# Interleaved column order for the matmul moving operands with matching PSUM read-out, and a reordered first-unit prologue on three engines

A Trainium2 kernel in raw Bass, reviewed for correctness before it was run.

## The reference

~~~python
import jax, jax.numpy as jnp
from jax import lax
import numpy as np
D_MODEL = 2048
BATCH = 1
SEQ = 256
DEPTH = 2
MIX_WIDTH = D_MODEL
HEAD_DIM = 128
ATTN_WIDTH = MIX_WIDTH // 2
N_HEADS = ATTN_WIDTH // HEAD_DIM
POOL_WIDTH = MIX_WIDTH - ATTN_WIDTH
POOL_WINDOWS = (2, 4, 8, 16)
N_POOL_GROUPS = len(POOL_WINDOWS)
POOL_GROUP = POOL_WIDTH // N_POOL_GROUPS
IN_WIDTH = 3 * ATTN_WIDTH + POOL_WIDTH
DILATED_CONFIGS = ((128, 1), (512, 4), (2048, 16))
Q_BLOCK = 64
ROPE_DIM = HEAD_DIM // 4
ROPE_THETA = 500000.0
D_FF = 4 * D_MODEL
EPS = 1e-6
NEG_BIG = -1e30
kernel_name = "hybrid_dilated_attn_multiscale_pool_encoder"
def rms_norm(x, g):
    xf = x.astype(jnp.float32)
    y = xf * lax.rsqrt(jnp.mean(xf * xf, axis=-1, keepdims=True) + EPS)
    return (y * g.astype(jnp.float32)).astype(x.dtype)
def partial_rope(x, positions):
    half = ROPE_DIM // 2
    inv_freq = jnp.power(ROPE_THETA, -jnp.arange(0, ROPE_DIM, 2, dtype=jnp.float32) / ROPE_DIM)
    ang = positions.astype(jnp.float32)[..., None] * inv_freq
    cos = jnp.cos(ang)[:, :, None, :]
    sin = jnp.sin(ang)[:, :, None, :]
    xr = x[..., :ROPE_DIM].astype(jnp.float32)
    x1, x2 = xr[..., :half], xr[..., half:]
    rot = jnp.concatenate([x1 * cos - x2 * sin, x2 * cos + x1 * sin], axis=-1)
    return jnp.concatenate([rot.astype(x.dtype), x[..., ROPE_DIM:]], axis=-1)
def dilated_window_attention(q, k, v, window, dilation):
    B, S, H, Dh = q.shape
    half = window // (2 * dilation)
    L = S // dilation
    nb = -(-L // Q_BLOCK)
    Lp = nb * Q_BLOCK
    kw = Q_BLOCK + 2 * half
    def to_sub(t):
        t = t.reshape(B, L, dilation, H, Dh).transpose(0, 2, 3, 1, 4)
        return jnp.pad(t, ((0, 0), (0, 0), (0, 0), (0, Lp - L), (0, 0)))
    qs, ks, vs = to_sub(q), to_sub(k), to_sub(v)
    qb = qs.reshape(B, dilation, H, nb, Q_BLOCK, Dh) * (Dh ** -0.5)
    pad = ((0, 0), (0, 0), (0, 0), (half, half), (0, 0))
    idx = jnp.arange(nb)[:, None] * Q_BLOCK + jnp.arange(kw)[None, :]
    kb = jnp.take(jnp.pad(ks, pad), idx, axis=3)
    vb = jnp.take(jnp.pad(vs, pad), idx, axis=3)
    s = jnp.einsum('brhnqd,brhnkd->brhnqk', qb, kb).astype(jnp.float32)
    key_pos = idx - half
    q_pos = jnp.arange(nb)[:, None] * Q_BLOCK + jnp.arange(Q_BLOCK)[None, :]
    rel = key_pos[:, None, :] - q_pos[:, :, None]
    valid = (jnp.abs(rel) <= half) & (key_pos[:, None, :] >= 0) & (key_pos[:, None, :] < L)
    s = jnp.where(valid, s, NEG_BIG)
    m = jnp.max(s, axis=-1, keepdims=True)
    p = jnp.exp(s - m)
    den = jnp.sum(p, axis=-1, keepdims=True)
    o = jnp.einsum('brhnqk,brhnkd->brhnqd', p.astype(vb.dtype), vb).astype(jnp.float32) / den
    lse = (m + jnp.log(den))[..., 0]
    o = o.reshape(B, dilation, H, Lp, Dh)[:, :, :, :L].transpose(0, 3, 1, 2, 4).reshape(B, S, H, Dh)
    lse = lse.reshape(B, dilation, H, Lp)[:, :, :, :L].transpose(0, 3, 1, 2).reshape(B, S, H)
    return o, lse
def dilated_mixture_attention(q, k, v):
    outs, lses = [], []
    for window, dilation in DILATED_CONFIGS:
        o, lse = dilated_window_attention(q, k, v, window, dilation)
        outs.append(o)
        lses.append(lse)
    w = jax.nn.softmax(jnp.stack(lses, axis=0), axis=0)
    out = jnp.sum(w[..., None] * jnp.stack(outs, axis=0), axis=0)
    return out.astype(q.dtype)
def multiscale_pool(u, w_pool, pool_scale):
    B, S, _ = u.shape
    uf = u.reshape(B, S, N_POOL_GROUPS, POOL_GROUP).astype(jnp.float32)
    c = jnp.pad(jnp.cumsum(uf, axis=1), ((0, 0), (1, 0), (0, 0), (0, 0)))
    pos = jnp.arange(S)
    outs = []
    for g, win in enumerate(POOL_WINDOWS):
        lo = jnp.clip(pos - win // 2, 0, S)
        hi = jnp.clip(pos + win // 2, 0, S)
        cnt = (hi - lo).astype(jnp.float32)[None, :, None]
        mean = (c[:, hi, g] - c[:, lo, g]) / cnt
        outs.append(mean - uf[:, :, g])
    pooled = jnp.stack(outs, axis=2).astype(u.dtype)
    y = jnp.einsum('bsgc,gcd->bsgd', pooled, w_pool)
    return y.reshape(B, S, POOL_WIDTH) * pool_scale
def hybrid_layer(x, positions, g_mix_pre, w_in, g_attn_out, w_pool, pool_scale, g_pool_out,
                 w_out, g_mix_post, g_ffn_pre, w_up, w_down, g_ffn_post):
    B, S, _ = x.shape
    h = rms_norm(x, g_mix_pre)
    proj = h @ w_in
    q = proj[..., :ATTN_WIDTH].reshape(B, S, N_HEADS, HEAD_DIM)
    k = proj[..., ATTN_WIDTH:2 * ATTN_WIDTH].reshape(B, S, N_HEADS, HEAD_DIM)
    v = proj[..., 2 * ATTN_WIDTH:3 * ATTN_WIDTH].reshape(B, S, N_HEADS, HEAD_DIM)
    u = proj[..., 3 * ATTN_WIDTH:]
    q = partial_rope(q, positions)
    k = partial_rope(k, positions)
    attn = dilated_mixture_attention(q, k, v).reshape(B, S, ATTN_WIDTH)
    pool = multiscale_pool(u, w_pool, pool_scale)
    mixed = jnp.concatenate([rms_norm(attn, g_attn_out), rms_norm(pool, g_pool_out)], axis=-1) @ w_out
    x = x + rms_norm(mixed, g_mix_post)
    f = jnp.square(jax.nn.relu(rms_norm(x, g_ffn_pre) @ w_up)) @ w_down
    return x + rms_norm(f, g_ffn_post)
def setup_inputs(seed: int = 0) -> dict:
    key = jax.random.key(seed)
    ks = jax.random.split(key, 16)
    f32 = jnp.float32
    def gain(k, n):
        return 1.0 + 0.05 * jax.random.normal(k, (DEPTH, n), f32)
    x = jax.random.normal(ks[0], (BATCH, SEQ, D_MODEL), f32)
    positions = jnp.broadcast_to(jnp.arange(SEQ, dtype=jnp.int32), (BATCH, SEQ))
    return {
        "x": x,
        "positions": positions,
        "g_mix_pre": gain(ks[1], D_MODEL),
        "w_in": jax.random.normal(ks[2], (DEPTH, D_MODEL, IN_WIDTH), f32) * D_MODEL ** -0.5,
        "g_attn_out": gain(ks[3], ATTN_WIDTH),
        "w_pool": jax.random.normal(ks[4], (DEPTH, N_POOL_GROUPS, POOL_GROUP, POOL_GROUP), f32) * POOL_GROUP ** -0.5,
        "pool_scale": 1.0 + 0.1 * jax.random.normal(ks[5], (DEPTH, POOL_WIDTH), f32),
        "g_pool_out": gain(ks[6], POOL_WIDTH),
        "w_out": jax.random.normal(ks[7], (DEPTH, MIX_WIDTH, D_MODEL), f32) * MIX_WIDTH ** -0.5,
        "g_mix_post": gain(ks[8], D_MODEL),
        "g_ffn_pre": gain(ks[9], D_MODEL),
        "w_up": jax.random.normal(ks[10], (DEPTH, D_MODEL, D_FF), f32) * D_MODEL ** -0.5,
        "w_down": jax.random.normal(ks[11], (DEPTH, D_FF, D_MODEL), f32) * D_FF ** -0.5,
        "g_ffn_post": gain(ks[12], D_MODEL),
    }
def reference(x, positions, g_mix_pre, w_in, g_attn_out, w_pool, pool_scale, g_pool_out,
              w_out, g_mix_post, g_ffn_pre, w_up, w_down, g_ffn_post):
    for l in range(DEPTH):
        x = hybrid_layer(x, positions, g_mix_pre[l], w_in[l], g_attn_out[l], w_pool[l],
                         pool_scale[l], g_pool_out[l], w_out[l], g_mix_post[l], g_ffn_pre[l],
                         w_up[l], w_down[l], g_ffn_post[l])
    return x
_drawn_inputs = setup_inputs
def setup_inputs(seed=0):
    import zlib
    import numpy as np
    out = dict(_drawn_inputs(seed))
    spreads = {}
    factors = {}
    for name, (base, spread) in spreads.items():
        noise = np.random.default_rng([zlib.crc32(name.encode()), seed]).standard_normal(out[name].shape)
        drawn = base * np.exp(spread * noise) if base else spread * noise
        out[name] = __import__('jax').numpy.asarray(drawn.astype(out[name].dtype))
    for name, factor in factors.items():
        out[name] = (out[name] * factor).astype(out[name].dtype)
    return out
~~~

## The kernel before

This version passed the check below.

Parts that the change does not touch are left out, as marked.

~~~python
import numpy as np
import concourse.bass as bass
from concourse import mybir
F32 = mybir.dt.float32
F32R = mybir.dt.float32r
I32 = mybir.dt.int32
ALU = mybir.AluOpType
ACT = mybir.ActivationFunctionType
AX = mybir.AxisListType
P = 128
D = 2048
SEQ = 256
DEPTH = 2
T = SEQ // P
HALF_W = D // 2
HEADS = HALF_W // 128
WINDOWS = (2, 4, 8, 16)
GROUP = HALF_W // len(WINDOWS)
D_FF = 4 * D
ROPE = 32
THETA = 500000.0
EPS = 1e-6
NEG_BIG = -1e30
CH = 512
KT = D // P
PAIRS = 4
FF_GROUPS = D_FF // D
UNITS_A = 8
CHUNKS = D // CH
HU_B1 = 2 * UNITS_A
HU_B2 = HU_B1 + CHUNKS
HU_F = HU_B2 + CHUNKS
HU_GROUP = 4 * CHUNKS
HU_LAYER = HU_F + FF_GROUPS * HU_GROUP
ACC_B1 = UNITS_A
ACC_B2 = ACC_B1 + CHUNKS
ACC_F = ACC_B2 + CHUNKS
ACC_LAYER = ACC_F + FF_GROUPS * 2 * CHUNKS
TB_QK = 4
TB_H2 = 12
TB_F = 16
TB_LAYER = TB_F + 1
XG_O = 0
XG_LAYER = 4
SQ_B2 = 4
SQ_H2 = 12
SQ_F = 20
SQ_LAYER = 28
RS_X1, RS_P, RS_A, RS_POST1, RS_X2, RS_POST2 = 0, 2, 3, 4, 6, 8
RS_LAYER = 10
COL_X1, COL_P, COL_A, COL_POST1, COL_X2, COL_POST2 = 0, 2, 4, 6, 8, 10
G_MIX, G_FFN, G_ATTN, G_POOL, G_SCALE, G_LAYER = 0, 16, 32, 40, 48, 56
# ... lines 53 to 58 left out
POST_LAYER = 14
POST_SLOT = {(1, 0, 3): 0, (1, 1, 2): 1, (1, 1, 3): 0, (0, 0, 3): 0, (0, 1, 3): 1}
LAST_LAYER = 2
EDGE = max(WINDOWS) // 2
RING = 2 * PAIRS
RAW = PAIRS
XG_SLOTS = 2
T_INIT = POST_LAYER // 2
# ... lines 67 to 69 left out
def build(nc, x_in, positions, g_mix_pre, w_in, g_attn_out, w_pool, pool_scale, g_pool_out,
# ... lines 71 to 145 left out
    acc_pair = [nc.alloc_psum_tensor(f"acc_pair{t}", [P, 2, CH], F32) for t in range(T)]
    acc_bank = [pair[:, 0, :] for pair in acc_pair]
    s_bank = [pair[:, 1, :] for pair in acc_pair]
    t_bank = [nc.alloc_psum_tensor(f"t_bank{n}", [P, CH], F32) for n in range(2)]
    o_bank = nc.alloc_psum_tensor("o_bank", [P, CH], F32)
    ssa_bank = nc.alloc_psum_tensor("ssa_bank", [P, CH], F32)
# ... lines 152 to 182 left out
    rope_step = sem("rope_step")
    s_done, score_ready, max_ready = sem("s_done"), sem("score_ready"), sem("max_ready")
    exp_done, rden_ready, prob_ready = sem("exp_done"), sem("rden_ready"), sem("prob_ready")
    o_done, o_squared, o_summed = sem("o_done"), sem("o_squared"), sem("o_summed")
    ssa_done = sem("ssa_done")
    def h_cols(t):
        return slice(t * P, (t + 1) * P)
    def c_cols(c):
        return slice(c * CH, (c + 1) * CH)
    ld = bass.ds
    def f_out(dst, u, t):
        return dst[:, ld(u * 4, 4), h_cols(t)]
    def f_part(dst, u, b):
        return dst[:, ld(u * 4 + 2 * b, 2), :]
    def h_pair(l, h, i):
        return 2 * (l * 16 + h * 8 + i)
    def result_stands(eng, t, result, hu):
        if t == 0:
            eng.wait_ge(acc_done, result + 1)
        else:
            eng.wait_ge(w_used, RING + PAIRS * hu + PAIRS)
    with nc.Block() as block:
        @block.sync
        def _(sp):
            x_rows = x_in[0].rearrange("(t p) d -> t p d", p=P)
            def load_x(t, c):
                sp.dma_start(x[:, t, c_cols(c)], x_rows[t][:, c_cols(c)]
                             ).then_inc(x_loaded[t * CHUNKS + c], 16)
            def load_half(w, l, row, col, hu, which=range(PAIRS)):
                for p in which:
                    sp.wait_ge(lo_made, hu * PAIRS + p + 1)
                    src = w[ld(l, 1), ld(row + p * 2 * P, 2 * P), ld(col, CH)]
                    sp.dma_start(raw[:, p, :].rearrange("p (k c) -> p k c", k=2),
                                 src.rearrange("a (k p) c -> p (a k) c", p=P)
                                 ).then_inc(raw_loaded[p], 16)
            def load_unit(w, l, row, col, hu):
                load_half(w, l, row, col, hu)
                load_half(w, l, row + HALF_W, col, hu + 1)
# ... lines 221 to 278 left out
            for t in range(T):
                for c in range(CHUNKS):
                    sp.wait_ge(x_ready, 16 * DEPTH + t * CHUNKS + c + 1)
                    sp.dma_start(out_rows[t][:, c_cols(c)], x[:, t, c_cols(c)]).then_inc(stored, 16)
            sp.wait_ge(stored, 16 * T * CHUNKS)
        @block.tensor
        def _(pe):
            def pair(t, p, hu, half, hi, lo, k0, bank, first, last, result):
                slot = half * PAIRS + p
                begin, end = first and p == 0, last and p == PAIRS - 1
                if begin:
                    pe.wait_ge(acc_free[t], result + 1)
                if t == 0:
                    pe.wait_ge(lo_made, hu * PAIRS + p + 1 + RAW)
                for k in range(2):
                    kt = k0 + 2 * p + k
                    xh, xl = hi[:, kt, h_cols(t)], lo[:, kt, h_cols(t)]
                    wh = w_hi[:, slot, c_cols(k)]
                    wl = w_lo[:, slot, c_cols(k)]
                    pe.matmul(bank[:, :], xh, wh, start=begin and k == 0, stop=False)
                    pe.matmul(bank[:, :], xh, wl, start=False, stop=False)
                    mm = pe.matmul(bank[:, :], xl, wh, start=False, stop=end and k == 1)
                if t == 1:
                    mm.then_inc(w_used, 1)
                elif end:
                    mm.then_inc(acc_done, 1)
            def unit(hu, result, hi, lo, before=None):
                for n in range(4):
                    t, half = n // 2, n % 2
                    for p in range(PAIRS):
                        if before is not None:
                            before(n, p)
                        pair(t, p, hu + half, half, hi, lo, 8 * half, acc_bank[t],
                             half == 0, half == 1, result)
            def turned_unit(hu, result, before=None):
                runs = (("high", (0, 1)), ("low", (0, 1, 2, 3)), ("high", (2, 3, 4, 5)),
                        ("low", (4, 5, 6, 7)), ("high", (6, 7)))
                for b in range(2):
                    pe.wait_ge(acc_free[b], result + 1)
                    reached = 0
                    for part, slots in runs:
                        for slot in slots:
                            half, p = slot // PAIRS, slot % PAIRS
                            again = slot < reached
                            if not again:
                                reached = slot + 1
                                if before is not None:
                                    before(2 * b + half, p)
                                if b == 0:
                                    pe.wait_ge(lo_made, (hu + half) * PAIRS + p + 1 + RAW)
                            for m in range(2):
                                for k in range(2):
                                    col = k * CH + (2 * b + m) * P
                                    x_both = h_both[:, 2 * slot + k, :, :]
                                    if part == "high":
                                        mm = pe.matmul(acc_pair[b][:, m, :],
                                                       w_hi[:, slot, col:col + P],
                                                       x_both.rearrange("p s n -> p (s n)"),
                                                       start=(slot, k) == (0, 0),
                                                       stop=(slot, k) == (7, 1))
                                    else:
                                        mm = pe.matmul(acc_pair[b][:, m, 0:SEQ],
                                                       w_lo[:, slot, col:col + P],
                                                       x_both[:, 0, :], start=False, stop=False)
                            if b == 1 and again:
                                mm.then_inc(w_used, 1)
                    if b == 0:
                        mm.then_inc(acc_done, 1)
            def h_turns(l, h, which):
                for i in which:
                    t, c = i // CHUNKS, i % CHUNKS
                    pe.wait_ge(x_ready, l * 16 + 8 * h + i + 1)
                    if i >= 2:
                        pe.wait_ge(h_lo_made, h_pair(l, h, i - 1))
                    for j in range(4):
                        tr = pe.transpose(t_bank[i % 2][:, h_cols(j)],
                                          x[:, t, c * CH + j * P:c * CH + (j + 1) * P],
                                          ident[:, :])
                    tr.then_inc(tb_done[i % 2], 1)
# ... lines 358 to 374 left out
            pe.transpose(s_bank[0][:, 0:2 * KT], rows_mix[:, :], ident[0:2 * KT, 0:2 * KT]
                         ).then_inc(gains_turned, 1)
            def x_turn(t, c):
                pe.wait_ge(x_loaded[t * CHUNKS + c], 16)
                if c == 1:
# ... lines 380 to 382 left out
                for j in range(4):
                    tr = pe.transpose(t_bank[t][:, h_cols(j)],
                                      x[:, t, c * CH + j * P:c * CH + (j + 1) * P], ident[:, :])
                tr.then_inc(tb_done[t], 1)
            def others_turn():
                pe.wait_ge(others_loaded, 16 * 4)
                pe.transpose(s_bank[1][:, 0:5 * KT], rows_others[:, :], ident[0:5 * KT, 0:5 * KT]
                             ).then_inc(gains_turned, 1)
            def first_slot(t, k):
                mm = pe.matmul(acc_bank[t][:, :], h_f[:, t, k, :], raw[:, 0, c_cols(k)],
                               start=k == 0, stop=False)
                if (t, k) == (1, 1):
                    mm.then_inc(raw_used, 1)
            def first_pair(t, s):
                half, p = s // PAIRS, s % PAIRS
                pe.wait_ge(h_lo_made, 2 * (2 * (s // 2) + t) + s % 2 + 1)
                pair(t, p, half, half, h_hi, h_lo, 8 * half, acc_bank[t], False, s == RING - 1, 0)
            x_turn(0, 0)
            idle_turns(6)
            for t in range(T):
                pe.wait_ge(acc_free[t], 1)
            pe.wait_ge(raw_loaded[0], 16)
            pe.wait_ge(h_f_ready, 1)
            first_slot(0, 0)
            x_turn(1, 0)
            first_slot(0, 1)
            pe.wait_ge(h_f_ready, 2)
            first_slot(1, 0)
            first_slot(1, 1)
            pe.sem_inc(w_used, 1)
            first_pair(0, 1)
            x_turn(0, 1)
            first_pair(1, 1)
            x_turn(1, 1)
            for c in range(1, CHUNKS):
                if c == 3:
                    others_turn()
                for t in range(T):
                    first_pair(t, 2 * c)
                    first_pair(t, 2 * c + 1)
                    if c < CHUNKS - 1:
                        x_turn(t, c + 1)
            for l in range(DEPTH):
                hu0 = l * HU_LAYER
# ... lines 427 to 430 left out
                def spread_rstd(n, p):
                    if (n, p) == (0, 2):
                        pe.wait_ge(rstd_ready, T + l * RS_LAYER + RS_X1 + T)
                        for t in range(T):
                            mm = pe.matmul(o_bank[:, h_cols(t)],
                                           rstd[:, COL_X1 + t:COL_X1 + t + 1].to_broadcast([P, P]),
                                           ident[:, :], start=True, stop=True)
                        mm.then_inc(row_done, 1)
                turned_unit(hu0 + 2, a0 + 1)
                turned_unit(hu0 + 4, a0 + 2, spread_rstd)
                with pe.Fori(3, 6) as u:
                    unit(hu0 + u * 2, a0 + u, h_hi, h_lo)
                def pool_out(g):
# ... lines 444 to 446 left out
                    for m in range(2):
                        for ct in range(2):
                            mm = pe.matmul(s_bank[g % 2][:, m * SEQ:(m + 1) * SEQ],
                                           w_pool_s[:, 2 * g + ct, m * P:(m + 1) * P],
                                           pooled_t[:, 2 * g + ct, :], start=ct == 0, stop=ct == 1)
                    mm.then_inc(y_done, 1)
                def sum_y():
                    pe.wait_ge(y_summed, l * 4 + 4)
                    for t in range(T):
                        for m in range(2):
                            mm = pe.matmul(ssa_bank[:, T + t:T + t + 1],
                                           y_sum[:, m * SEQ + t * P:m * SEQ + (t + 1) * P],
                                           ones[:, :], start=m == 0, stop=m == 1)
                    mm.then_inc(ssy_done, 1)
                def turn_qk(c):
                    if c == 0:
# ... lines 463 to 473 left out
                def scores(c):
                    for e in range(2):
# ... lines 476 to 480 left out
                        for t in range(T):
                            mm = pe.matmul(s_bank[e][:, t * SEQ:(t + 1) * SEQ],
                                           qk_t[:, e, h_cols(t)], qk_t[:, e, SEQ:2 * SEQ],
                                           start=True, stop=True)
                        mm.then_inc(s_done, 1)
                def turn_probs(c):
                    for e in range(2):
# ... lines 488 to 495 left out
                def mix_values(c):
# ... lines 497 to 502 left out
                    for e in range(2):
                        h = 2 * c + e
                        pe.wait_ge(tb_free[e], l * 8 + 2 * c + 2)
                        for kt in range(T):
                            mm = pe.matmul(o_bank[:, e * SEQ:(e + 1) * SEQ],
                                           proj[:, 6 + h // 4, kt, h_cols(h % 4)],
                                           probs_t[:, e, kt, :], start=kt == 0, stop=kt == 1)
                    mm.then_inc(o_done, 1)
                def with_v0(n, p):
                    if (n, p) == (0, 2):
# ... lines 513 to 541 left out
                for c0 in range(0, CHUNKS, 2):
                    for t in range(T):
                        for c in (c0, c0 + 1):
                            for p in range(PAIRS):
# ... lines 546 to 552 left out
                                if (c, t, p) == (0, 0, 0):
                                    pe.wait_ge(o_summed, l * 4 + 4)
                                    for tt in range(T):
                                        for e in range(2):
                                            o = e * SEQ + tt * P
                                            mm = pe.matmul(ssa_bank[:, tt:tt + 1],
                                                           o_sqsum[:, o:o + P], ones[:, :],
                                                           start=e == 0, stop=e == 1)
                                    mm.then_inc(ssa_done, 1)
                                if (c, t, p) == (2, 1, 3):
                                    h_turns(l, 1, (0, 1))
# ... lines 564 to 605 left out
        def _(act):
            def split_hi(hu, half, which=range(PAIRS)):
                for p in which:
                    act.wait_ge(raw_loaded[p], hu * 16 + 16)
                    act.wait_ge(w_used, hu * PAIRS + p + 1)
                    act.copy(w_hi[:, half * PAIRS + p, :], raw[:, p, :]).then_inc(hi_made, 1)
            def h_hi_pair(bank, g, dst):
                for n in range(2):
                    for j in (2 * n, 2 * n + 1):
                        hi = act.mul(dst[:, j, :], bank[:, h_cols(j)],
                                     gain[:, g + j:g + j + 1])
                    hi.then_inc(h_hi_made, 1)
            def stationary_hi(i, dst, slot, k):
                act.wait_ge(xg_ready, i + 1)
                act.copy(dst, xg[:, slot, :].rearrange("p (k n) -> p k n", k=k)).then_inc(st_hi, 1)
            def h_chunks(l, h, which):
                for i in which:
                    t, c = i // CHUNKS, i % CHUNKS
                    act.wait_ge(tb_done[i % 2], l * TB_LAYER + (0, TB_H2)[h] + i // 2 + 1)
                    h_hi_pair(t_bank[i % 2], (G_MIX, G_FFN)[h] + 4 * c,
                              h_hi[:, 4 * c:4 * c + 4, h_cols(t)])
            def h_squares(l, h, t, which=range(CHUNKS)):
                for c in which:
                    i = t * CHUNKS + c
                    if l or h:
                        act.wait_ge(x_ready, l * 16 + 8 * h + i + 1)
                    else:
                        act.wait_ge(x_loaded[i], 16)
                    if h or i:
                        act.wait_ge(sq_done, l * SQ_LAYER + (0, SQ_H2)[h] + i)
                    act.activation(junk[:, :], x[:, t, c_cols(c)], ACT.Square,
                                   accum_out=ss_x[:, t, c:c + 1]).then_inc(sq_done, 1)
            def activate(l, t):
                result_stands(act, t, l * ACC_LAYER + ACC_F, l * HU_LAYER + HU_F + 1)
                act.activation(act_f[:, t, :], acc_bank[t][:, :], ACT.Relu
                               ).then_inc(acc_free[t], 1)
                act.wait_ge(acc_free[t], 1 + l * ACC_LAYER + ACC_F + 1)
                act.activation(act_f[:, t, :], act_f[:, t, :], ACT.Square
                               ).then_inc(f_ready, 1)
            def h_first_unit(l, h, hu):
                split_hi(hu + 1, 1, (1, 2, 3))
                h_chunks(l, h, (4, 5))
                if h:
                    activate(l, 0)
                else:
                    h_squares(l, h, 0, (0, 1))
                h_chunks(l, h, (6, 7))
                if not h:
                    h_squares(l, h, 0, (2, 3))
            def take_proj(l, u, t):
                act.wait_ge(rstd_ready, T + l * RS_LAYER + RS_X1 + t + 1)
                result_stands(act, t, l * ACC_LAYER + u, l * HU_LAYER + u * 2 + 1)
                act.mul(proj_out(u, t), acc_bank[t][:, :], rstd[:, COL_X1 + t:COL_X1 + t + 1]
                        ).then_inc(acc_free[t], 1)
            def proj_out(u, t):
                if isinstance(u, int):
                    return proj[:, max(u, 2), t, :]
                return proj[:, ld(u, 1), t, :].rearrange("p a c -> p (a c)")
            def h_first(t):
                act.wait_ge(h_f_ready, t + 1)
                act.copy(h_hi[:, 0:4, h_cols(t)], h_f[:, t, :, :]).then_inc(h_hi_made, 2)
            def h_chunk(t, c):
                act.wait_ge(tb_done[t], c + 1)
# ... lines 669 to 675 left out
            split_hi(0, 0, (1,))
            h_first(1)
            split_hi(0, 0, (2,))
            act.wait_ge(gain_ready, 1)
            h_chunk(0, 1)
            split_hi(0, 0, (3,))
            h_chunk(1, 1)
            h_squares(0, 0, 0, (0,))
            split_hi(1, 1, (0,))
            h_chunk(0, 2)
            split_hi(1, 1, (1,))
            h_chunk(1, 2)
            h_squares(0, 0, 0, (1, 2))
            split_hi(1, 1, (2,))
            h_chunk(0, 3)
            split_hi(1, 1, (3,))
            h_chunk(1, 3)
            h_squares(0, 0, 0, (3,))
            for l in range(DEPTH):
                hu0 = l * HU_LAYER
                a0 = l * ACC_LAYER
                xg0 = l * XG_LAYER
                if l > 0:
                    h_first_unit(l, 0, hu0)
                split_hi(hu0 + 2, 0, (0, 1))
                take_proj(l, 0, 0)
                split_hi(hu0 + 2, 0, (2, 3))
                split_hi(hu0 + 3, 1)
                take_proj(l, 0, 1)
                split_hi(hu0 + 4, 0)
                split_hi(hu0 + 5, 1)
                act.wait_ge(row_done, l + 1)
                act.copy(rstd_row[:, :], o_bank[:, 0:SEQ]).then_inc(row_ready, 1)
                split_hi(hu0 + 6, 0)
                split_hi(hu0 + 7, 1)
                with act.Fori(3, 6) as u:
# ... lines 712 to 763 left out
                def take_probs_t(c):
                    for e in range(2):
                        act.wait_ge(tb_done[e], l * TB_LAYER + TB_QK + 2 * c + 2)
                        act.copy(probs_t[:, e, :, :],
                                 t_bank[e][:, :].rearrange("p (k n) -> p k n", k=2)
                                 ).then_inc(tb_free[e], 1)
                def take_mix(t, c):
                    act.wait_ge(rstd_ready, T + l * RS_LAYER + RS_P + 1)
                    result_stands(act, t, a0 + ACC_B1 + c, hu0 + HU_B1 + c)
                    act.mul(acc[:, t, c_cols(c)], acc_bank[t][:, :],
                            rstd[:, COL_P + t:COL_P + t + 1]).then_inc(acc_free[t], 1)
                for c in range(CHUNKS):
                    hu = hu0 + HU_B1 + c
                    take_probs_t(c)
                    act.wait_ge(o_done, l * 4 + c + 1)
                    if c > 0:
                        act.wait_ge(o_summed, l * 4 + c)
                    act.activation(o_sq[:, :], o_bank[:, :], ACT.Square).then_inc(o_squared, 1)
                    if c + 1 < CHUNKS:
# ... lines 783 to 793 left out
                def post_square(base, n, result, t, c):
                    act.wait_ge(acc_free[t], 1 + result + 1)
                    act.wait_ge(sq_done, l * SQ_LAYER + base + n)
                    act.activation(junk[:, :], acc[:, t, ld(c * CH, CH)], ACT.Square,
                                   accum_out=ss_post[:, t, ld(c, 1)]).then_inc(sq_done, 1)
                def mix_square(t, c):
                    post_square(SQ_B2, mix_order(t, c), a0 + ACC_B2 + c, t, c)
# ... lines 801 to 874 left out
        def _(dve):
            def split_lo(hu, half, which=range(PAIRS)):
                for p in which:
                    dve.wait_ge(hi_made, hu * PAIRS + p + 1)
                    slot = half * PAIRS + p
                    dve.tensor_tensor(w_lo[:, slot, :], raw[:, p, :],
                                      w_hi[:, slot, :].bitcast(F32), ALU.subtract
                                      ).then_inc(lo_made, 1)
            def scaled(i, slot, bank, g, k):
                dve.wait_ge(st_lo, i + 1)
                dve.tensor_tensor(
# ... lines 886 to 892 left out
            def add_posts(l, h, which):
                for i in which:
# ... lines 895 to 907 left out
                    dve.scalar_tensor_tensor(x[:, t, c_cols(c)], part,
                                             rstd[:, col:col + 1], x[:, t, c_cols(c)],
                                             ALU.mult, ALU.add).then_inc(x_ready, 1)
            def last_gain(l, h, t, result):
                c = CHUNKS - 1
                dve.wait_ge(post_row_loaded, l * 32 + 16 * (2 - h))
                dve.wait_ge(acc_free[t], 1 + result + 1)
                dve.tensor_tensor(xg[:, POST_SLOT[h, t, c], :], acc[:, t, c_cols(c)],
                                  post_row[:, c_cols(c)], ALU.mult).then_inc(last_ready, 1)
            def h_chunks(l, h, which):
                for i in which:
                    t, c = i // CHUNKS, i % CHUNKS
                    g = (G_MIX, G_FFN)[h] + 4 * c
                    for n in range(2):
# ... lines 922 to 928 left out
                        lo.then_inc(h_lo_made, 1)
            def squares(l, which):
                for c in which:
                    if l:
# ... lines 933 to 938 left out
                    dve.scalar_tensor_tensor(xg[:, c % 2, :], part, 1.0, part, ALU.mult, ALU.mult,
                                             accum_out=ss_x[:, 1, c:c + 1]).then_inc(x_squared, 1)
            def mean_x(l, h, t):
                if h or t == 0:
                    dve.wait_ge(sq_done, l * SQ_LAYER + (0, SQ_H2)[h] + 4 + 4 * t)
# ... lines 944 to 962 left out
            dve.memset(ones[:, :], 1.0).then_inc(ones_made, 1)
            dve.memset(rstd[:, :], 1.0).then_inc(setup_done, 1)
            dve.memset(gains_d[:, :, DEPTH, :], 0.0).then_inc(setup_done, 1)
            dve.memset(gains_half[:, :, DEPTH, :], 0.0).then_inc(setup_done, 1)
            dve.wait_ge(gains_turned, 1)
            dve.tensor_copy(gain[:, G_MIX:G_MIX + KT], s_bank[0][:, 0:KT]).then_inc(gain_ready, 1)
            dve.tensor_copy(gains_d[:, 0, 0:DEPTH, :],
                            s_bank[0][:, 0:2 * KT].rearrange("p (l k) -> p l k", l=DEPTH)
# ... lines 971 to 996 left out
            h_first(1)
            split_lo(0, 0, (1,))
            h_first_lo(1)
            split_lo(0, 0, (2,))
            h_chunk(0, 1)
            split_lo(0, 0, (3,))
            h_chunk(1, 1)
            squares(0, (0,))
            split_lo(1, 1, (0,))
            h_chunk(0, 2)
            split_lo(1, 1, (1,))
            h_chunk(1, 2)
            squares(0, (1, 2))
            split_lo(1, 1, (2,))
            h_chunk(0, 3)
            split_lo(1, 1, (3,))
            h_chunk(1, 3)
            squares(0, (3,))
            mean_x(0, 0, 0)
            mean_x(0, 0, 1)
            for n in range(2 * CHUNKS):
                dve.wait_ge(x_loaded[n], 16)
            dve.sem_inc(x_ready, 2 * CHUNKS)
            def other_gains():
                dve.wait_ge(gains_turned, 2)
                half = KT // 2
                for at_col, n, src in ((G_FFN, KT, 0), (G_ATTN, half, 2 * KT)):
                    dve.tensor_copy(gain[:, at_col:at_col + n], s_bank[1][:, src:src + n]
                                    ).then_inc(gain_ready, 1)
                dve.tensor_copy(gains_d[:, 1, 0:DEPTH, :],
                                s_bank[1][:, 0:2 * KT].rearrange("p (l k) -> p l k", l=DEPTH)
                                ).then_inc(gains_ready, 1)
                def half_rows(n):
# ... lines 1030 to 1037 left out
                                gains_half[:, 1:3, 0, :]).then_inc(gain_ready, 1)
                dve.wait_ge(gain_ready, 4)
                dve.wait_ge(setup_done, 3)
            for l in range(DEPTH):
                hu0 = l * HU_LAYER
                a0 = l * ACC_LAYER
                xg0 = l * XG_LAYER
                if l > 0:
                    h_first_unit(l, 0, hu0)
                split_lo(hu0 + 2, 0)
                if l > 0:
                    squares(l, (0, 1))
                else:
                    other_gains()
                split_lo(hu0 + 3, 1, (0,))
                if l > 0:
                    squares(l, (2, 3))
                split_lo(hu0 + 3, 1, (1,))
                if l > 0:
                    mean_x(l, 0, 1)
                split_lo(hu0 + 3, 1, (2, 3))
                steps = [l * 20]
                def u_do(ins):
                    steps[0] += 1
                    ins.then_inc(u_step, 1)
                    dve.wait_ge(u_step, steps[0])
                def turned_u(pos, b):
                    g = 2 * (pos - 1) + b
                    result_stands(dve, b, a0 + pos, hu0 + 2 * pos + 1)
                    dve.tensor_reduce(u_t[:, 2 * g:2 * g + 2, EDGE:EDGE + SEQ],
                                      acc_pair[b][:, :, :].rearrange("p k (s n) -> p k n s", s=2),
                                      AX.X, ALU.add).then_inc(acc_free[b], 1)
                def pool_rows(g):
                    u = u_t[:, 2 * g:2 * g + 2, :]
                    inner = u[:, :, EDGE:EDGE + SEQ]
                    dve.wait_ge(acc_free[g % 2], 1 + a0 + 1 + g // 2 + 1)
                    dve.wait_ge(row_ready, l + 1)
                    u_do(dve.tensor_tensor(inner, inner,
                                           rstd_row[:, None, :].to_broadcast([P, 2, SEQ]), ALU.mult))
                    lo, hi, now = 0, wide_row, u
                    for n in range(g + 1):
# ... lines 1079 to 1146 left out
                dve.tensor_scalar(mean_sq[:, COL_P:COL_P + 2], ssa_bank[:, T:2 * T],
                                  1.0 / HALF_W, EPS, ALU.mult, ALU.add).then_inc(mean_ready, 1)
                def masked_scores(c):
                    for e in range(2):
# ... lines 1151 to 1154 left out
                        dve.scalar_tensor_tensor(
                            probs[:, e].rearrange("p t n -> p (t n)"), s_bank[e][:, :],
                            float(P) ** -0.5, bias[:, :, :].rearrange("p t n -> p (t n)"),
                            ALU.mult, ALU.add).then_inc(score_ready, 1)
                        dve.wait_ge(score_ready, l * HEADS + h + 1)
                        dve.tensor_reduce(neg_max[:, h, :], probs[:, e, :, :], AX.X, ALU.max,
                                          negate=True).then_inc(max_ready, 1)
                def normalised(c):
                    for e in range(2):
# ... lines 1164 to 1169 left out
                        dve.tensor_scalar(probs[:, e, 1, :], probs[:, e, 1, :], rden[:, h, 1:2],
                                          None, ALU.mult).then_inc(prob_ready, 1)
                split_lo(hu0 + 16, 0)
                dve.wait_ge(bias_ready, 1)
# ... lines 1174 to 1176 left out
                for c in range(CHUNKS):
# ... lines 1178 to 1182 left out
                    else:
                        dve.wait_ge(o_summed, l * 4 + c)
                        dve.tensor_tensor(o_sqsum[:, :], o_sqsum[:, :], o_sq[:, :], ALU.add
                                          ).then_inc(o_summed, 1)
                    split_lo(hu + 1, 1 - c % 2, (1,))
                    if c + 1 < CHUNKS:
                        masked_scores(c + 1)
                        normalised(c + 1)
                    split_lo(hu + 1, 1 - c % 2, (2, 3))
                    split_lo(hu + 2, c % 2, (0,))
                split_lo(hu0 + HU_B2 + 1, 1, (1, 2, 3))
                def mixed(t, c):
                    result_stands(dve, t, a0 + ACC_B2 + c, hu0 + HU_B2 + c)
                    dve.scalar_tensor_tensor(acc[:, t, c_cols(c)],
                                             (acc_bank, s_bank)[c % 2][t][:, :],
                                             rstd[:, COL_A + t:COL_A + t + 1],
                                             acc[:, t, c_cols(c)], ALU.mult, ALU.add
                                             ).then_inc(acc_free[t], 1)
                def mean_post(base, n, col, t):
                    dve.wait_ge(sq_done, l * SQ_LAYER + base + n + 1)
                    mean(col + t, ss_post[:, t, :])
                dve.wait_ge(ssa_done, l + 1)
                dve.tensor_scalar(mean_sq[:, COL_A:COL_A + 2], ssa_bank[:, 0:2],
                                  1.0 / HALF_W, EPS, ALU.mult, ALU.add).then_inc(mean_ready, 1)
                dve.wait_ge(rstd_ready, T + l * RS_LAYER + RS_A + 1)
                mixed(0, 0)
# ... lines 1209 to 1229 left out
                    dve.wait_ge(fhi_made, l * 32 + t + 1)
                    dve.tensor_tensor(f_out(f_lo, 0, t),
                                      t_bank[t][:, :].rearrange("p (k n) -> p k n", k=4),
                                      f_out(f_hi, 0, t).bitcast(F32), ALU.subtract
                                      ).then_inc(flo_made, 1)
                def turned_square(g, u, b):
                    result_stands(dve, b, a0 + ACC_F + g * 8 + u,
                                  hu0 + HU_F + g * HU_GROUP + u * 2 + 1)
                    z = act_f[:, b, :].rearrange("p (k n) -> p k n", k=2)
                    dve.tensor_reduce(z, acc_pair[b][:, :, :].rearrange("p k (s n) -> p k n s", s=2),
                                      AX.X, ALU.add).then_inc(acc_free[b], 1)
                    dve.wait_ge(acc_free[b], 1 + a0 + ACC_F + g * 8 + u + 1)
                    dve.scalar_tensor_tensor(z, z, 0.0, z, ALU.max, ALU.mult
                                             ).then_inc(f_ready, 1)
                def turned_lo(g, u, b):
                    dve.wait_ge(fhi_made, l * 32 + g * 8 + u * 2 + b + 1)
                    dve.tensor_tensor(f_part(f_lo, u, b),
                                      act_f[:, b, :].rearrange("p (k n) -> p k n", k=2),
                                      f_part(f_hi, u, b).bitcast(F32), ALU.subtract
                                      ).then_inc(flo_made, 1)
                def down_sum(g, c, t, first):
                    result_stands(dve, t, a0 + ACC_F + g * 8 + CHUNKS + c,
                                  hu0 + HU_F + g * HU_GROUP + 2 * CHUNKS + c * 2 + 1)
                    dst = acc[:, t, ld(c * CH, CH)]
                    over_mean = rstd[:, COL_X2 + t:COL_X2 + t + 1]
                    if first:
                        dve.tensor_scalar(dst, acc_bank[t][:, :], over_mean, None, ALU.mult
                                          ).then_inc(acc_free[t], 1)
                    else:
                        dve.scalar_tensor_tensor(dst, acc_bank[t][:, :], over_mean, dst,
                                                 ALU.mult, ALU.add).then_inc(acc_free[t], 1)
                def group(g, first, last):
                    hu = hu0 + HU_F + g * HU_GROUP
                    def turned_unit(u):
                        turned_square(g, u, 0)
                        split_lo(hu + u * 2 + 2, 0, (0,))
                        turned_lo(g, u, 0)
                        split_lo(hu + u * 2 + 2, 0, (1, 2, 3))
                        split_lo(hu + u * 2 + 3, 1, (0, 1, 2))
# ... lines 1269 to 1318 left out
        def _(pool):
            def stationary_lo(i, hi, lo, slot, k):
                pool.wait_ge(st_hi, i + 1)
                pool.tensor_tensor(lo, xg[:, slot, :].rearrange("p (k n) -> p k n", k=k),
# ... lines 1323 to 1326 left out
            def root(l, rs, col, n=1):
                pool.wait_ge(mean_ready, l * RS_LAYER + rs + 1)
                pool.tensor_tensor(rstd[:, col:col + n], mean_sq[:, col:col + n],
                                   minus_one[:, :] if col in (COL_X2, COL_X2 + 1)
                                   else minus_half[:, 0:n], ALU.pow).then_inc(rstd_ready, 1)
            def post_gain(l, h, t, c):
                pool.wait_ge(sq_done, l * SQ_LAYER + (SQ_F, SQ_B2)[h]
# ... lines 1334 to 1337 left out
            def side_gain(h, t, c, result):
                pool.wait_ge(acc_free[t], 1 + result + 1)
                pool.tensor_tensor(xg[:, POST_SLOT[h, t, c], :], acc[:, t, c_cols(c)],
                                   post_row[:, c_cols(c)], ALU.mult).then_inc(post_ready, 1)
            pool.sem_inc(st_lo, XG_SLOTS)
            pool.sem_inc(rstd_ready, T)
# ... lines 1344 to 1468 left out
_INS = ("x", "positions", "g_mix_pre", "w_in", "g_attn_out", "w_pool", "pool_scale", "g_pool_out",
        "w_out", "g_mix_post", "g_ffn_pre", "w_up", "w_down", "g_ffn_post")
def kernel(**inputs):
# ... lines 1472 to 1475 left out
    for name in _INS:
        a = np.ascontiguousarray(inputs[name])
        arrays[f"in_{name}"] = a
        args.append(nc.dram_tensor(f"in_{name}", a.shape, mybir.dt.from_np(a.dtype),
                                   kind="ExternalInput").ap())
    out = nc.dram_tensor("out", (1, SEQ, D), F32, kind="ExternalOutput").ap()
# ... lines 1482 to 1485 left out
~~~

## The change

Every matmul on the weights of `w_in`, `w_out`, `w_up` or `w_down` streams its moving operand with the two halves of the row alternating, so PSUM holds the columns in turn. Each instruction that empties such a bank reads it with the inverse pattern, so SBUF layouts stay as they were. In the first layer's prologue, the second chunk's transposes move ahead of the first weight pairs. The splitting of half-unit 2 moves forward between the last chunks, so the next unit's weights are ready sooner.

~~~diff
--- before.py
+++ after.py
@@ -188,8 +188,14 @@
     def h_cols(t):
         return slice(t * P, (t + 1) * P)
     def c_cols(c):
         return slice(c * CH, (c + 1) * CH)
+    def halves(row):
+        return row.rearrange("p (a n) -> p a n", a=2)
+    def in_turn(row):
+        return row.rearrange("p (a n) -> p n a", a=2)
+    def put_back(row):
+        return row.rearrange("p (n a) -> p a n", a=2)
     ld = bass.ds
     def f_out(dst, u, t):
         return dst[:, ld(u * 4, 4), h_cols(t)]
     def f_part(dst, u, b):
@@ -292,10 +298,10 @@
                     pe.wait_ge(lo_made, hu * PAIRS + p + 1 + RAW)
                 for k in range(2):
                     kt = k0 + 2 * p + k
                     xh, xl = hi[:, kt, h_cols(t)], lo[:, kt, h_cols(t)]
-                    wh = w_hi[:, slot, c_cols(k)]
-                    wl = w_lo[:, slot, c_cols(k)]
+                    wh = in_turn(w_hi[:, slot, c_cols(k)])
+                    wl = in_turn(w_lo[:, slot, c_cols(k)])
                     pe.matmul(bank[:, :], xh, wh, start=begin and k == 0, stop=False)
                     pe.matmul(bank[:, :], xh, wl, start=False, stop=False)
                     mm = pe.matmul(bank[:, :], xl, wh, start=False, stop=end and k == 1)
                 if t == 1:
@@ -332,15 +338,17 @@
                                     x_both = h_both[:, 2 * slot + k, :, :]
                                     if part == "high":
                                         mm = pe.matmul(acc_pair[b][:, m, :],
                                                        w_hi[:, slot, col:col + P],
-                                                       x_both.rearrange("p s n -> p (s n)"),
+                                                       x_both.rearrange("p s (a n) -> p s n a", a=2),
                                                        start=(slot, k) == (0, 0),
                                                        stop=(slot, k) == (7, 1))
                                     else:
                                         mm = pe.matmul(acc_pair[b][:, m, 0:SEQ],
                                                        w_lo[:, slot, col:col + P],
-                                                       x_both[:, 0, :], start=False, stop=False)
+                                                       x_both[:, 0, :].rearrange(
+                                                           "p (a n) -> p n a", a=2),
+                                                       start=False, stop=False)
                             if b == 1 and again:
                                 mm.then_inc(w_used, 1)
                     if b == 0:
                         mm.then_inc(acc_done, 1)
@@ -388,9 +396,9 @@
                 pe.wait_ge(others_loaded, 16 * 4)
                 pe.transpose(s_bank[1][:, 0:5 * KT], rows_others[:, :], ident[0:5 * KT, 0:5 * KT]
                              ).then_inc(gains_turned, 1)
             def first_slot(t, k):
-                mm = pe.matmul(acc_bank[t][:, :], h_f[:, t, k, :], raw[:, 0, c_cols(k)],
+                mm = pe.matmul(acc_bank[t][:, :], h_f[:, t, k, :], in_turn(raw[:, 0, c_cols(k)]),
                                start=k == 0, stop=False)
                 if (t, k) == (1, 1):
                     mm.then_inc(raw_used, 1)
             def first_pair(t, s):
@@ -409,12 +417,12 @@
             pe.wait_ge(h_f_ready, 2)
             first_slot(1, 0)
             first_slot(1, 1)
             pe.sem_inc(w_used, 1)
+            x_turn(0, 1)
             first_pair(0, 1)
-            x_turn(0, 1)
+            x_turn(1, 1)
             first_pair(1, 1)
-            x_turn(1, 1)
             for c in range(1, CHUNKS):
                 if c == 3:
                     others_turn()
                 for t in range(T):
@@ -636,9 +644,9 @@
                     act.activation(junk[:, :], x[:, t, c_cols(c)], ACT.Square,
                                    accum_out=ss_x[:, t, c:c + 1]).then_inc(sq_done, 1)
             def activate(l, t):
                 result_stands(act, t, l * ACC_LAYER + ACC_F, l * HU_LAYER + HU_F + 1)
-                act.activation(act_f[:, t, :], acc_bank[t][:, :], ACT.Relu
+                act.activation(halves(act_f[:, t, :]), put_back(acc_bank[t]), ACT.Relu
                                ).then_inc(acc_free[t], 1)
                 act.wait_ge(acc_free[t], 1 + l * ACC_LAYER + ACC_F + 1)
                 act.activation(act_f[:, t, :], act_f[:, t, :], ACT.Square
                                ).then_inc(f_ready, 1)
@@ -654,9 +662,9 @@
                     h_squares(l, h, 0, (2, 3))
             def take_proj(l, u, t):
                 act.wait_ge(rstd_ready, T + l * RS_LAYER + RS_X1 + t + 1)
                 result_stands(act, t, l * ACC_LAYER + u, l * HU_LAYER + u * 2 + 1)
-                act.mul(proj_out(u, t), acc_bank[t][:, :], rstd[:, COL_X1 + t:COL_X1 + t + 1]
+                act.mul(halves(proj_out(u, t)), put_back(acc_bank[t]), rstd[:, COL_X1 + t:COL_X1 + t + 1]
                         ).then_inc(acc_free[t], 1)
             def proj_out(u, t):
                 if isinstance(u, int):
                     return proj[:, max(u, 2), t, :]
@@ -681,26 +689,31 @@
             split_hi(0, 0, (3,))
             h_chunk(1, 1)
             h_squares(0, 0, 0, (0,))
             split_hi(1, 1, (0,))
+            h_squares(0, 0, 0, (1,))
+            split_hi(1, 1, (1,))
             h_chunk(0, 2)
-            split_hi(1, 1, (1,))
+            split_hi(1, 1, (2,))
             h_chunk(1, 2)
-            h_squares(0, 0, 0, (1, 2))
-            split_hi(1, 1, (2,))
+            split_hi(1, 1, (3,))
+            h_squares(0, 0, 0, (2,))
+            split_hi(2, 0, (0,))
             h_chunk(0, 3)
-            split_hi(1, 1, (3,))
+            split_hi(2, 0, (1,))
+            h_squares(0, 0, 0, (3,))
             h_chunk(1, 3)
-            h_squares(0, 0, 0, (3,))
+            split_hi(2, 0, (2,))
             for l in range(DEPTH):
                 hu0 = l * HU_LAYER
                 a0 = l * ACC_LAYER
                 xg0 = l * XG_LAYER
                 if l > 0:
                     h_first_unit(l, 0, hu0)
-                split_hi(hu0 + 2, 0, (0, 1))
+                if l > 0:
+                    split_hi(hu0 + 2, 0, (0, 1))
                 take_proj(l, 0, 0)
-                split_hi(hu0 + 2, 0, (2, 3))
+                split_hi(hu0 + 2, 0, (2, 3) if l else (3,))
                 split_hi(hu0 + 3, 1)
                 take_proj(l, 0, 1)
                 split_hi(hu0 + 4, 0)
                 split_hi(hu0 + 5, 1)
@@ -769,9 +782,9 @@
                                  ).then_inc(tb_free[e], 1)
                 def take_mix(t, c):
                     act.wait_ge(rstd_ready, T + l * RS_LAYER + RS_P + 1)
                     result_stands(act, t, a0 + ACC_B1 + c, hu0 + HU_B1 + c)
-                    act.mul(acc[:, t, c_cols(c)], acc_bank[t][:, :],
+                    act.mul(halves(acc[:, t, c_cols(c)]), put_back(acc_bank[t]),
                             rstd[:, COL_P + t:COL_P + t + 1]).then_inc(acc_free[t], 1)
                 for c in range(CHUNKS):
                     hu = hu0 + HU_B1 + c
                     take_probs_t(c)
@@ -1002,19 +1015,23 @@
             split_lo(0, 0, (3,))
             h_chunk(1, 1)
             squares(0, (0,))
             split_lo(1, 1, (0,))
+            squares(0, (1,))
+            split_lo(1, 1, (1,))
             h_chunk(0, 2)
-            split_lo(1, 1, (1,))
+            split_lo(1, 1, (2,))
             h_chunk(1, 2)
-            squares(0, (1, 2))
-            split_lo(1, 1, (2,))
+            split_lo(1, 1, (3,))
+            squares(0, (2,))
+            split_lo(2, 0, (0,))
             h_chunk(0, 3)
-            split_lo(1, 1, (3,))
+            split_lo(2, 0, (1,))
+            squares(0, (3,))
             h_chunk(1, 3)
-            squares(0, (3,))
             mean_x(0, 0, 0)
             mean_x(0, 0, 1)
+            split_lo(2, 0, (2,))
             for n in range(2 * CHUNKS):
                 dve.wait_ge(x_loaded[n], 16)
             dve.sem_inc(x_ready, 2 * CHUNKS)
             def other_gains():
@@ -1043,19 +1060,19 @@
                 a0 = l * ACC_LAYER
                 xg0 = l * XG_LAYER
                 if l > 0:
                     h_first_unit(l, 0, hu0)
-                split_lo(hu0 + 2, 0)
                 if l > 0:
+                    split_lo(hu0 + 2, 0)
                     squares(l, (0, 1))
+                    split_lo(hu0 + 3, 1, (0,))
+                    squares(l, (2, 3))
+                    split_lo(hu0 + 3, 1, (1,))
+                    mean_x(l, 0, 1)
                 else:
+                    split_lo(2, 0, (3,))
+                    split_lo(3, 1, (0, 1))
                     other_gains()
-                split_lo(hu0 + 3, 1, (0,))
-                if l > 0:
-                    squares(l, (2, 3))
-                split_lo(hu0 + 3, 1, (1,))
-                if l > 0:
-                    mean_x(l, 0, 1)
                 split_lo(hu0 + 3, 1, (2, 3))
                 steps = [l * 20]
                 def u_do(ins):
                     steps[0] += 1
@@ -1063,10 +1080,12 @@
                     dve.wait_ge(u_step, steps[0])
                 def turned_u(pos, b):
                     g = 2 * (pos - 1) + b
                     result_stands(dve, b, a0 + pos, hu0 + 2 * pos + 1)
-                    dve.tensor_reduce(u_t[:, 2 * g:2 * g + 2, EDGE:EDGE + SEQ],
-                                      acc_pair[b][:, :, :].rearrange("p k (s n) -> p k n s", s=2),
+                    dve.tensor_reduce(u_t[:, 2 * g:2 * g + 2, EDGE:EDGE + SEQ].rearrange(
+                                          "p k (a n) -> p k a n", a=2),
+                                      acc_pair[b][:, :, :].rearrange("p k (s n a) -> p k a n s",
+                                                                     s=2, a=2),
                                       AX.X, ALU.add).then_inc(acc_free[b], 1)
                 def pool_rows(g):
                     u = u_t[:, 2 * g:2 * g + 2, :]
                     inner = u[:, :, EDGE:EDGE + SEQ]
@@ -1192,12 +1211,12 @@
                     split_lo(hu + 2, c % 2, (0,))
                 split_lo(hu0 + HU_B2 + 1, 1, (1, 2, 3))
                 def mixed(t, c):
                     result_stands(dve, t, a0 + ACC_B2 + c, hu0 + HU_B2 + c)
-                    dve.scalar_tensor_tensor(acc[:, t, c_cols(c)],
-                                             (acc_bank, s_bank)[c % 2][t][:, :],
+                    dst = halves(acc[:, t, c_cols(c)])
+                    dve.scalar_tensor_tensor(dst, put_back((acc_bank, s_bank)[c % 2][t]),
                                              rstd[:, COL_A + t:COL_A + t + 1],
-                                             acc[:, t, c_cols(c)], ALU.mult, ALU.add
+                                             dst, ALU.mult, ALU.add
                                              ).then_inc(acc_free[t], 1)
                 def mean_post(base, n, col, t):
                     dve.wait_ge(sq_done, l * SQ_LAYER + base + n + 1)
                     mean(col + t, ss_post[:, t, :])
@@ -1235,9 +1254,11 @@
                 def turned_square(g, u, b):
                     result_stands(dve, b, a0 + ACC_F + g * 8 + u,
                                   hu0 + HU_F + g * HU_GROUP + u * 2 + 1)
                     z = act_f[:, b, :].rearrange("p (k n) -> p k n", k=2)
-                    dve.tensor_reduce(z, acc_pair[b][:, :, :].rearrange("p k (s n) -> p k n s", s=2),
+                    dve.tensor_reduce(act_f[:, b, :].rearrange("p (k a n) -> p k a n", k=2, a=2),
+                                      acc_pair[b][:, :, :].rearrange("p k (s n a) -> p k a n s",
+                                                                     s=2, a=2),
                                       AX.X, ALU.add).then_inc(acc_free[b], 1)
                     dve.wait_ge(acc_free[b], 1 + a0 + ACC_F + g * 8 + u + 1)
                     dve.scalar_tensor_tensor(z, z, 0.0, z, ALU.max, ALU.mult
                                              ).then_inc(f_ready, 1)
@@ -1249,15 +1270,15 @@
                                       ).then_inc(flo_made, 1)
                 def down_sum(g, c, t, first):
                     result_stands(dve, t, a0 + ACC_F + g * 8 + CHUNKS + c,
                                   hu0 + HU_F + g * HU_GROUP + 2 * CHUNKS + c * 2 + 1)
-                    dst = acc[:, t, ld(c * CH, CH)]
+                    dst = halves(acc[:, t, ld(c * CH, CH)])
                     over_mean = rstd[:, COL_X2 + t:COL_X2 + t + 1]
                     if first:
-                        dve.tensor_scalar(dst, acc_bank[t][:, :], over_mean, None, ALU.mult
+                        dve.tensor_scalar(dst, put_back(acc_bank[t]), over_mean, None, ALU.mult
                                           ).then_inc(acc_free[t], 1)
                     else:
-                        dve.scalar_tensor_tensor(dst, acc_bank[t][:, :], over_mean, dst,
+                        dve.scalar_tensor_tensor(dst, put_back(acc_bank[t]), over_mean, dst,
                                                  ALU.mult, ALU.add).then_inc(acc_free[t], 1)
                 def group(g, first, last):
                     hu = hu0 + HU_F + g * HU_GROUP
                     def turned_unit(u):
~~~

## The check

The check is the build for the chip, then a run in the instruction-level simulator with its race detector on. The run must end, and the outputs must be finite and agree with the reference within bounds. The ways it can end:

A. it passes
B. a data race: two accesses to the same memory (SBUF, PSUM or DRAM) that nothing orders, a PSUM bank conflict among them
C. a semaphore race: a wait that different increments can meet, or an increment or clear that is not ordered with a wait and can change what the wait sees
D. deadlock or hang: instructions wait on each other for ever, whether the build finds the cycle, the simulator stops, or the run times out
E. NaN or inf turns up in an output or on the way
F. wrong values: finite, but they differ from the reference by more than the check allows
G. a read of memory that was never written or still holds another tile's data, or an access out of bounds
H. the build refuses the kernel: no space, an operand or instruction that the hardware rules do not allow, or a check of the builder such as low-precision accumulation
I. the chip stops the program with an error

## The review, before the run

**Column order, row units.** `in_turn` sends source column a*256+n to PSUM column 2n+a. `put_back` reads 2n+a into position (a, n), and `halves` writes that to a*256+n, so the pair is an identity. `first_slot` opens the same accumulation and uses `in_turn` on `raw`, so it agrees with `first_pair`.

Results of `pair` are emptied by `take_proj`, `activate`, `take_mix`, `mixed` (both `acc_bank` and `s_bank`) and `down_sum`. All five were changed. These cover units 0 and 3 to 7, the first up unit, B1, B2 and the down sums. A further reader in the omitted lines would give wrong values, but none is visible.

**Column order, turned units.** The high part uses `"p s (a n) -> p s n a"`, giving column s*256+2n+a. The low part writes columns 0:256 with `"p (a n) -> p n a"`, which matches s=0. Both reductions read `"p k (s n a) -> p k a n s"` and sum over s. Their outputs are k, a, n with n=128, so `u_t` and `act_f` end in natural order. `rstd_row` stays natural and meets a natural `u_t`.

**Operand rules.** The high moving operand has three free dimensions (2, 128, 2) and 512 elements into one bank. The reduction input has four free dimensions, at the 4-D limit that the Trainium skill's SBUF page gives. `mixed` and `down_sum` each have one PSUM input. The matmul output stays two-dimensional while the moving operand gains dimensions. The float32r operand now has an innermost run of two with a large step. No code shown proves the builder accepts either, so this place deserves the least trust.

**Transposes moved.** `x_turn(0, 1)` and `x_turn(1, 1)` now run before `first_pair(0, 1)` and `first_pair(1, 1)`. Both still follow `pe.wait_ge(h_f_ready, 2)`, and ACT's `h_first` copies `h_f`, not the bank. If DVE's hidden `h_first_lo` read `t_bank`, this would race; a saved `h_f` makes that unlikely. Their inputs need only x loads, which do not wait on `w_used`.

**Weight ring.** `split_hi(2, 0, ...)` waits `w_used` >= 9, 10 and 11 for p = 0, 1, 2. The base is 8. `pe.sem_inc(w_used, 1)` gives 9, `first_pair(1, 1)` gives 10 and `first_pair(1, 2)` gives 11. Slot 0 of `w_hi` and `w_lo` is unused by the first unit, so 9 is safe. `w_lo` slots 1 and 2 are ordered through `hi_made`.

The `hi_made` sequence is (1,3), (2,0), (2,1), (2,2), then (2,3), and `split_lo` follows the same order. Neither duplicates nor skips an entry. The `l > 0` branches keep their old order.

**Deadlock.** ACT's `split_hi(2, 0, (0,))` needs `raw_loaded[0]` >= 48, hence `lo_made` >= 9. That is `split_lo(1, 1, (0,))`, far earlier on DVE. `h_chunk(0, 3)` needs `x_turn(0, 3)`, after `first_pair(0, 5)`, which needs `lo_made` >= 10 and `h_lo_made` >= 10. DVE supplies both before its own `split_lo(2, 0, (0,))`.

`split_hi(2, 0, (2,))` needs only 11, reached in PE's c=1 trip. DVE's `split_lo(2, 0, (3,))` follows ACT's `take_proj(0, 0, 0)`, whose means come earlier on DVE. No cycle appears; a hidden SP wait before half-unit 2 is the remaining doubt.

**Gains in `s_bank[1]`.** `other_gains` now follows `split_lo(3, 1, (0, 1))`. The turned unit overwrites this bank only in b=1. Its b=0 pass first waits for the lo parts of (3,2) and (3,3), which DVE makes after `other_gains`. The read remains ordered.

**Squares.** ACT's `h_squares` waits on each `x_loaded[i]`. DVE's `squares(0, (3,))` now precedes `h_chunk(1, 3)`, so it relies on its own hidden load wait; the `if l:` split suggests one. Both finish before the means.

**Numerics.** The products and the accumulation order per output element are unchanged. No new uninitialised read appears.

Chances: A 74%, B 6%, C 1%, D 5%, E 1%, F 5%, G 1%, H 6%, I 1%.

Forecast: A

## The result

The version passed the check. It also gave the right result on a Trainium2 chip.

## An earlier try

An earlier version of this change read memory that it had not written, or went out of bounds:

~~~text
RuntimeError: Attempt to read data for sbuf tensor mean_sq_94 (id: 51) accessed memory that's uninitialized
~~~

From that version to this one:

~~~diff
--- before.py
+++ after.py
@@ -1021,21 +1021,21 @@
             h_chunk(0, 2)
             split_lo(1, 1, (2,))
             h_chunk(1, 2)
             split_lo(1, 1, (3,))
             squares(0, (2,))
             split_lo(2, 0, (0,))
             h_chunk(0, 3)
             split_lo(2, 0, (1,))
             squares(0, (3,))
-            mean_x(0, 0, 1)
             h_chunk(1, 3)
             mean_x(0, 0, 0)
+            mean_x(0, 0, 1)
             split_lo(2, 0, (2,))
             for n in range(2 * CHUNKS):
                 dve.wait_ge(x_loaded[n], 16)
             dve.sem_inc(x_ready, 2 * CHUNKS)
             def other_gains():
                 dve.wait_ge(gains_turned, 2)
                 half = KT // 2
                 for at_col, n, src in ((G_FFN, KT, 0), (G_ATTN, half, 2 * KT)):
                     dve.tensor_copy(gain[:, at_col:at_col + n], s_bank[1][:, src:src + n]
~~~

## Which parts matter

Each of these was run through the same check:

- the change without its part at lines 336 to 392 (from `x_both.rearrange("p s n -> p (s n)"),`) of the kernel before: gave wrong values ("output 0 (1, 256, 2048): relative error 1.009e+00 (under 2e-2 is asked for); farthest at (0, 212, 1109): -7.563626289367676 for 3.8123738765716553")
- the change without its part at lines 413 to 658 (from `first_pair(0, 1)`) of the kernel before: gave wrong values ("output 0 (1, 256, 2048): relative error 8.688e-01 (under 2e-2 is asked for); farthest at (0, 187, 848): -2.4826643466949463 for 7.8621087074279785")

## Why

**Column order, row units.** `in_turn` puts column a*256+n of a 512-column row at PSUM column 2n+a. `put_back` reads 2n+a as (a, n), and `halves` stores it at a*256+n, so the pair is an identity. Every visible reader of a `pair` result applies it: `take_proj`, `activate`, `take_mix`, `mixed` and `down_sum`.

A missed reader gives finite, permuted numbers. Leaving out lines 413 to 658 shows this. It restores the plain reads in `activate` and `take_proj`, and the old place of `x_turn(0, 1)` and `x_turn(1, 1)`. The run ended with relative error 8.688e-01. The plain reads explain that; the old transpose order was part of the kernel that passed.

**Column order, turned units.** The high part fills column s*256+2n+a. The low part adds to columns 0:256 with the same 2n+a, so both meet the same token. The reductions read `"p k (s n a) -> p k a n s"` and store a, n in natural order.

Leaving out lines 336 to 392 restores the natural stream in both parts and in `first_slot`, while the readers still undo an interleave. It gave relative error 1.009e+00. That run does not separate the three edits. By the code, `first_slot` alone would also be wrong, since `first_pair` adds interleaved columns to the same bank (not run).

**Order of the means.** The earlier try called `mean_x(0, 0, 1)` before `mean_x(0, 0, 0)` and stopped on an uninitialised read of `mean_sq_94`. Moving that call behind `h_chunk(1, 3)` and `mean_x(0, 0, 0)` is the whole difference.

The likely cause is on Pool: `root` waits `mean_ready` >= `l * RS_LAYER + rs + 1`, then reads the columns that its caller named. The semaphore counts means and does not say which column was written. With token tile 1 first, a count of 1 stands while column 0 is empty. The calls of `root` are left out, so this is the likeliest reader, not a proven one.

**Weight ring.** `w_used` starts at 8, since `result_stands` asks for 16 after the first eight slots. `split_hi(2, 0, ...)` for pairs 0, 1 and 2 waits for 9, 10 and 11. These come from `pe.sem_inc(w_used, 1)`, `first_pair(1, 1)` and `first_pair(1, 2)`. The increment for t = 1 follows the t = 0 matmuls on the same slot, so old weights are finished with. ACT and DVE both keep the order (2,0), (2,1), (2,2), (2,3); a swap on one engine would break the counted waits (not run).

**No cycle.** Loading half-unit 2, pair 0 needs `lo_made` >= 9, which `split_lo(1, 1, (0,))` gives much earlier on DVE. `mean_x(0, 0, 0)` waits for four ACT squares, the last after `split_hi(2, 0, (1,))`. That split needs `w_used` >= 10 and `lo_made` >= 10, both supplied earlier. `split_lo(2, 0, (3,))` waits for ACT's split behind `take_proj(0, 0, 0)`, whose means DVE has already made.

**Reused banks.** `x_turn(0, 1)` now writes `t_bank[0]` before the `h_lo_made` wait in `first_pair(0, 1)`. The waits on `h_f_ready` stand before it, and the race detector found nothing. `other_gains` reads `s_bank[1]`, which the turned unit overwrites in b = 1. The b = 0 pass first needs `lo_made` >= 20, made on DVE after `other_gains`.

**Not settled.** No run reverts the `take_mix`, `mixed` or `down_sum` edits alone, nor the ACT and DVE prologue alone. The lines under `if c == 1:` in `x_turn`, the rest of `mean_x` and the Pool calls are left out.

## On a chip

The version gave the right result on a Trainium2 chip, so the new operand patterns ran there. The Trainium skill's PSUM page says the hardware does not arbitrate bank collisions but raises an error, and that colliding reads mostly return wrong data and colliding writes are mostly dropped. One reported result leaves other timings untested, and nothing shown tells whether the interleave or the new order is faster.

## The review in hindsight

The forecast was right. The deciding step was to list the writers and readers of each accumulator and find the interleave and its inverse on every visible pair: "the pair is an identity" for the row units, and "natural order" for the turned ones. The two runs with parts left out confirm that a one-sided edit gives wrong values. The ring counts of 9, 10 and 11 and the argument for `s_bank[1]` also hold.

The place given least trust, operand rules for the moving operand's added dimensions and the strided float32r stream, was closed by the build and by the chip run.

There is one real gap. The review ends its squares paragraph with "Both finish before the means" and goes no further. It did not check the order of the two means themselves, though the calls around them were rearranged. `root` reads a column named by `col` behind a bare count on `mean_ready`, which makes that order a condition. The earlier try changed that order and stopped. In this version the order is the old one, so the gap cost nothing.

## What to carry to other kernels

When a layout is permuted on its way into an accumulator, list every writer that adds to it and every reader that empties it, and check that all use one permutation and its inverse; a one-sided edit here gave finite wrong values. When instructions are moved within one engine's program, look for semaphores that count events while the waiter reads a particular slot. Producers behind such a count must keep their order unless the waits change with them; the earlier try, with two means swapped, stopped on an uninitialised read.
